# A change to a kernel

A Trainium2 kernel in raw Bass. Each change is traced through the code before it is run; then its result is given, and at the end why.

## The inputs

From the reference program:

~~~python
D_MODEL = 1024
BATCH = 1
SEQ = 2048
DEPTH = 1
DEC_BATCH = 8
DEC_SEQ = 4
PAST_LEN = 16384
PAGE_SIZE = 128
MIX_W = D_MODEL
H_GLA = 4
DV_GLA = MIX_W // 2 // H_GLA
DK_GLA = DV_GLA // 2
GLA_RANK = 16
GLA_TAU = 16.0
H_GDN = 4
DK_GDN = MIX_W // 2 // H_GDN
DV_GDN = DK_GDN
GDN_CONV_W = 4
D_FF = ((8 * D_MODEL // 3) + 127) // 128 * 128
FFN_CONV_W = 3
CHUNK = 32
EPS = 1e-6
GLA_QK = H_GLA * DK_GLA
GLA_V = H_GLA * DV_GLA
GDN_QK = H_GDN * DK_GDN
GDN_V = H_GDN * DV_GDN
GDN_CONV_C = 2 * GDN_QK + GDN_V
IN_SIZES = [GLA_QK, GLA_QK, GLA_V, GLA_V, GLA_RANK, GDN_CONV_C, GDN_V, H_GDN, H_GDN]
N_IN = sum(IN_SIZES)
IN_IDX = list(np.cumsum(IN_SIZES)[:-1].tolist())
kernel_name = "hymba_gla_gdn_convffn_step"
_drawn_inputs = setup_inputs
def setup_inputs(seed: int = 0) -> dict:
    key = jax.random.key(seed)
    ks = jax.random.split(key, 24)
    nrm = jax.random.normal
    f32 = jnp.float32
    dt_min, dt_max = 0.001, 0.1
    dt0 = jnp.exp(jax.random.uniform(ks[13], (DEPTH, H_GDN), f32) * (np.log(dt_max) - np.log(dt_min)) + np.log(dt_min))
    return {
        "x_prompt": nrm(ks[0], (BATCH, SEQ, D_MODEL), f32),
        "x_sample": nrm(ks[1], (DEC_BATCH, DEC_SEQ, D_MODEL), f32),
        "state_gla": 0.3 * nrm(ks[2], (DEPTH, DEC_BATCH, H_GLA, DK_GLA, DV_GLA), f32),
        "state_gdn": 0.1 * nrm(ks[3], (DEPTH, DEC_BATCH, H_GDN, DK_GDN, DV_GDN), f32),
        "state_gdn_conv": nrm(ks[4], (DEPTH, DEC_BATCH, GDN_CONV_W - 1, GDN_CONV_C), f32),
        "state_ffn_conv": nrm(ks[5], (DEPTH, DEC_BATCH, FFN_CONV_W - 1, 2 * D_FF), f32),
        "norm1_g": 1.0 + 0.02 * nrm(ks[6], (DEPTH, D_MODEL), f32),
        "w_in": nrm(ks[7], (DEPTH, D_MODEL, N_IN), f32) * D_MODEL ** -0.5,
        "gla_w_a2": nrm(ks[8], (DEPTH, GLA_RANK, GLA_QK), f32) * GLA_RANK ** -0.5,
        "gla_b_a": 0.1 * nrm(ks[9], (DEPTH, GLA_QK), f32),
        "gla_norm_g": 1.0 + 0.02 * nrm(ks[10], (DEPTH, DV_GLA), f32),
        "gdn_conv_w": nrm(ks[11], (DEPTH, GDN_CONV_W, GDN_CONV_C), f32) * GDN_CONV_W ** -0.5,
        "gdn_a_log": jnp.log(jax.random.uniform(ks[12], (DEPTH, H_GDN), f32, 1.0, 16.0)),
        "gdn_dt_bias": dt0 + jnp.log(-jnp.expm1(-dt0)),
        "gdn_norm_g": 1.0 + 0.02 * nrm(ks[14], (DEPTH, DV_GDN), f32),
        "w_out": nrm(ks[15], (DEPTH, MIX_W, D_MODEL), f32) * MIX_W ** -0.5,
        "norm2_g": 1.0 + 0.02 * nrm(ks[16], (DEPTH, D_MODEL), f32),
        "w_up": nrm(ks[17], (DEPTH, D_MODEL, 2 * D_FF), f32) * D_MODEL ** -0.5,
        "ffn_conv_w": nrm(ks[18], (DEPTH, FFN_CONV_W, 2 * D_FF), f32) * FFN_CONV_W ** -0.5,
        "w_down": nrm(ks[19], (DEPTH, D_FF, D_MODEL), f32) * D_FF ** -0.5,
        "norm_f_g": 1.0 + 0.02 * nrm(ks[20], (D_MODEL,), f32),
    }
def setup_inputs(seed=0):
    import zlib
    import numpy as np
    out = dict(_drawn_inputs(seed))
    spreads = {}
    factors = {'gla_norm_g': 6.229, 'gdn_norm_g': 7.196, 'norm2_g': 2.864, 'norm_f_g': 2.95}
    for name, (base, spread) in spreads.items():
        noise = np.random.default_rng([zlib.crc32(name.encode()), seed]).standard_normal(out[name].shape)
        drawn = base * np.exp(spread * noise) if base else spread * noise
        out[name] = __import__('jax').numpy.asarray(drawn.astype(out[name].dtype))
    for name, factor in factors.items():
        out[name] = (out[name] * factor).astype(out[name].dtype)
    return out
~~~

## The kernel

This version passes the check below. Parts that the changes do not touch are left out, as marked.

~~~python
import math
from contextlib import ExitStack
from functools import partial
from itertools import product as every
import concourse.bass as bass
from concourse import mybir
F32 = mybir.dt.float32
I32 = mybir.dt.int32
ALU = mybir.AluOpType
ACT = mybir.ActivationFunctionType
AX_X = mybir.AxisListType.X
D = 1024
T = 2048
NB, TS = 8, 4
S = NB * TS
C = 128
TILES = T // C
KT = D // C
# ... lines 19 to 22 left out
CT = QKV // C
NIN = 3608
GROUPS = 8
PARTS = 4 * GROUPS
GW = NIN // GROUPS
O_QA, O_VA, O_GA, O_LOW, O_QKV, O_Z, O_BETA, O_DEC = 0, 512, 1024, 1536, 1552, 3088, 3600, 3604
EPS = 1e-6
ABS_BITS = 0x7FFFFFFF
SPANS = [64, 32, 16, 8, 4, 2, 1]
NL = len(SPANS)
SAMPLE_LEVELS = [NL - 2, NL - 1]
E_LAST, E_ZERO = NL, NL + 1
LN_AND_EXP = "natural_log_exp_and_others"
NE = NL + 2
ROUND = 3
ROUNDS = (NL + ROUND) // ROUND
# ... lines 39 to 46 stand in the diff
X_PARTS = ((0, 0, B11), (1, 0, B21), (0, 1, T3), (1, 1, B22))
N0 = 256
def early(arena):
    xb = arena[:, A_X:A_X + 7 * 4 * 528].rearrange("p (b k n) -> p b k n", b=7, k=4)
    wu = arena[:, A_WU:A_WU + 2 * KT * C].rearrange("p (e k c) -> p e k c", e=2, k=KT)
    cwt = arena[:, A_TAPS:A_TAPS + 2 * FT * 19].rearrange("p (c r) -> p c r", r=19)
    return xb, wu, cwt
def sample_states(arena):
    return [arena[:, at:at + n * NB * DV].rearrange("p (h b v) -> p h b v", h=n, b=NB) for at, n in ((0, 2), (4096, H))]
def mixers(nc, arena, s_states_out, x_prompt, x_sample, x_t, state_gla, state_gdn, state_conv, norm1_g, w_in, w_a2, b_a,
           gla_g, conv_w, a_log, dt_bias, gdn_g, w_out, norm2_g, resid, hn_t,
           gla_p, gdn_p, conv_p, conv_s, w_up, ffn_taps):
    with ExitStack() as ctx:
        def sb(name, shape, dt=F32):
            return ctx.enter_context(nc.sbuf_tensor(name, shape, dt))
        bank = [ctx.enter_context(nc.psum_tensor(f"mixer_bank{i}", [C, 512], F32)) for i in range(8)]
        w = arena[:, :].rearrange("p (k n) -> p k n", k=KT)
        ident = sb("ident", [C, C])
# ... lines 65 to 72 left out
        g1 = sb("g1", [C, KT])
        g2 = sb("g2", [C, KT])
# ... lines 75 to 83 left out
        xc = sb("xc", [C, KT, C])
# ... lines 85 to 87 left out
        hs = yo[:, :].rearrange("p (k i) -> p k i", k=KT)
# ... lines 89 to 95 left out
        hnt = sb("hnt", [C, KT, C])
# ... lines 97 to 115 left out
        junk = cx[:, 0:KT, 3:3 + C]
        cv = sb("cv", [C, CT, C])
        th = sb("th", [C, CT, C])
# ... lines 119 to 127 left out
        qe_, ex_, th_ = (v[:].rearrange("p l g i -> p (l g i)") if v is not th else
                         v[:].rearrange("p c i -> p (c i)") for v in (qe, ex, th))
# ... lines 130 to 136 left out
        osq = [cv[:, 8:12, :], kb]
# ... lines 138 to 142 left out
        def after_w(at_, n, *dims):
            v = arena[:, at_:at_ + n]
            names = " ".join("abc"[:len(dims)])
            return v.rearrange(f"p ({names}) -> p {names}", **dict(zip("abc", dims)))
        hs_gla, hs_gdn = sample_states(arena)
# ... lines 148 to 150 left out
        mk_gdn = arena[:, 2048:3072].rearrange("p (b v) -> p b v", b=NB)
        mv_gla = [v.rearrange("p (b v) -> p b v", v=DV) for v in
                  (hnt[0:S, :, :].rearrange("p k i -> p (k i)"), xt[0:S, :], arena[0:S, 3072:4096],
                   arena[0:S, A_MV_GLA:A_MV_GLA + 512],
# ... lines 155 to 162 left out
        xb, wu0, cwt = early(arena)
        taken = []
        def sem(name):
            taken.append(ctx.enter_context(nc.semaphore(name)))
            return taken[-1]
# ... lines 168 to 324 left out
        def level_out(a, l, e, N):
            n = N // 2 if l < NL else N
            c0 = 128 * (a % ROUND) if l < NL else 256
            return bank[5 + 2 * e][0:N, c0:c0 + 2 * (64 if l < NL else 128)]\
# ... lines 329 to 340 left out
        def _(sp):
# ... lines 342 to 345 left out
            for half, loaded in enumerate((s_w_half, s_w_loaded[0])):
                ks = slice(half * KT // 2, (half + 1) * KT // 2)
# ... lines 348 to 369 left out
            def wo_chunk(j, i):
                e, k = divmod(i % 16, KT)
# ... lines 372 to 414 left out
            sp.dma_start(xc[:, :, 0:S], x_columns[:, :, T:T + S]).then_inc(s_xc_loaded, 16)
# ... lines 416 to 434 left out
            for g in range(2):
                for half, part, slot in X_PARTS:
                    c0 = 2 * N0 * g + N0 * part
                    sp.dma_start(xb[:, slot, :, g * N0:(g + 1) * N0],
                                 hn_out[:, half * KT // 2:(half + 1) * KT // 2, c0:c0 + N0])\
# ... lines 440 to 481 left out
            sp.dma_start(resid[T:T + S, :], yo[0:S, :]).then_inc(s_resid_stored, 16)
            sp.wait_ge(s_hs_made, YT)
            sp.dma_start(hn_out[:, :, T:T + S], hs[:, :, 0:S]).then_inc(s_states_out, 16)
# ... lines 485 to 492 left out
        def _(gp):
            gp.memset(ident[:, :], 0.0).then_inc(s_ident_made, 1)
            gp.wait_ge(s_ident_made, 1)
            gp.affine_select(out=ident[:, :], in_=ident[:, :], compare_op=ALU.not_equal, fill=1.0, base=0,
# ... lines 497 to 527 left out
            gp.tensor_tensor(incl_s[:, :], ident[0:S, 0:S], level[0:S, la_, 0:S], ALU.add)\
# ... lines 529 to 569 left out
            def difference(out, a, b):
                for k in range(KT // 2):
# ... lines 572 to 575 left out
            difference(b[T1], b[T3], b[B11]).then_inc(s_early_step, 1)
# ... lines 577 to 584 left out
        def _(pe):
            def project(m, part, N):
# ... lines 587 to 600 left out
                for k in range(quarter * KT // 4, (quarter + 1) * KT // 4):
                    x = pe.matmul(bank[ring(g)][0:N, 0:GW], hnt[:, k, 0:N], w[:, k, g * GW:(g + 1) * GW],
                                  start=(k == 0), stop=(k == KT - 1))
                if quarter == 3:
                    x.then_inc(s_proj_done, 1)
            def project_sample(part):
                m = TILES + 1
                if part >= 2 * KT:
                    return
                r, k = divmod(part, KT)
# ... lines 611 to 613 left out
                if part == KT:
                    pe.wait_ge(s_out_out, 2 * m - 4)
                for g in range(4):
                    c0 = (4 * r + g) * GW
                    x = pe.matmul(bank[1 - r][S * g:S * g + S, 0:GW], hnt[:, k, 0:S], w[:, k, c0:c0 + GW],
                                  start=(k == 0), stop=(k == KT - 1))
                if k == KT - 1:
                    x.then_inc(s_proj_done, 4)
            def project_out(t, part, N, banks_free):
# ... lines 623 to 628 left out
                for k in range(quarter * KT // 4, (quarter + 1) * KT // 4):
                    i = 8 * e + k
                    pe.wait_ge(s_wo_loaded[i % 4], 64 * (t - 1) + 16 * (i // 4 + 1))
                    pe.matmul(bank[e if t == TILES else 0][0:N, :], mixt[k // H][:, k % H, 0:N], wo[i % 4][:, :],
                              start=(k == 0), stop=(k == KT - 1)).then_inc(s_wo_used, 1)
            def project_sample_out(first, last):
                for i in range(first, last):
# ... lines 636 to 642 left out
                    for half in range(2):
                        r = slice(S * (2 * e + half), S * (2 * e + half) + S)
                        x = pe.matmul(bank[0][r, 0:256], mixt[k // H][:, k % H, 0:S],
                                      chunk[:, 256 * half:256 * half + 256], start=(k == 0), stop=(k == KT - 1))
                    x.then_inc(s_wo_used, 1)
            def y_turn(t, N, half):
                if half == 0:
                    pe.wait_ge(s_yn_made, t)
                for k in range(4):
                    c0 = (4 * half + k) * C
                    x = pe.transpose(heads(half)[:, k, 0:N], yn[0:N, c0:c0 + C], ident[0:N, 0:N])
                x.then_inc((s_y_half_turned, s_y_turned)[half], 1)
            def turn_heads(t, N):
# ... lines 656 to 658 left out
                for g in range(4):
                    x = pe.transpose(heads(2)[:, g, 0:N], proj[0:N, g * C:(g + 1) * C], ident[0:N, 0:N])
# ... lines 661 to 663 left out
                pe.transpose(bank[6][0:RANK, 0:N], proj[0:N, O_LOW:O_LOW + RANK], ident[0:N, 0:N])\
                    .then_inc(s_turned, 1)
            def mixer(t, n, sample, fill, turn_y, following):
# ... lines 667 to 671 left out
                for p in range(3):
                    if p == 2:
                        pe.wait_ge(s_mix_out, 2 * t)
                    for g in range(4):
                        c0 = O_QKV + (4 * p + g) * C
                        x = pe.transpose(heads(3 + p)[:, g, 0:N], proj[0:N, c0:c0 + C], ident[0:N, 0:N])
# ... lines 678 to 728 left out
                for p in range(2):
# ... lines 730 to 733 left out
                    else:
                        x = pe.matmul(bank[3 + p][:, :], ones[:, :],
                                      th[:, 4 * p:4 * p + 4, :].rearrange("p h i -> p (h i)"),
# ... lines 737 to 740 left out
                for g in range(2):
                    x = pe.transpose(bank[6][0:N, 256 + g * C:256 + (g + 1) * C], kl[:, g, 0:N], ident[:, :])
                x.then_inc(s_kl_turned, 1)
                pe.wait_ge(s_norm_ln, n)
                for h in range(H):
                    x = pe.transpose(heads(4)[0:N, h, :], cv[:, 8 + h, 0:N], ident[:, :])
# ... lines 747 to 778 left out
                for h in range(H):
                    x = pe.transpose(heads(3)[0:N, h, :], cv[:, 4 + h, 0:N], ident[:, :])
                x.then_inc(s_k_turned, 1)
                for h in range(H):
                    x = pe.matmul(heads(5)[0:N, h, 0:N], cv[:, 4 + h, 0:N], cv[:, 4 + h, 0:N],
                                  start=True, stop=True)
                x.then_inc(s_kk_done, 1)
                for h in range(H):
                    x = pe.matmul(heads(7)[0:N, h, 0:N], cv[:, 4 + h, 0:N], cv[:, h, 0:N],
# ... lines 788 to 798 left out
                def turn_mixed(g):
# ... lines 800 to 802 left out
                    for h in range(H):
                        x = pe.transpose(heads(7 - 2 * g)[:, h, 0:N], osq[g][0:N, h, :], ident[0:N, 0:N])
# ... lines 805 to 815 left out
                for a, l in enumerate(reversed(levels)):
# ... lines 817 to 823 left out
                    for h in range(H):
                        if a:
                            x = block_products(a, l, heads(5)[0:N, h], ltm[0:N, h], xi[0:N, h], 0, N)
                        else:
                            x = pe.transpose(heads(5)[0:N, h, 0:N], ltm[0:N, h, 0:N], ident[0:N, 0:N])
                    x.then_inc(s_p_done, 1)
                    if a == NL - 1:
                        for h in range(H):
                            x = pe.transpose(heads(4)[0:N, h, 0:N], xi[0:N, h, 0:N], ident[0:N, 0:N])
# ... lines 833 to 855 left out
                    for h in range(H):
                        if a:
                            x = block_products(a, l, heads(4)[0:N, h], new[0:N, h], xit[0:N, h], 1, N)
                        else:
                            x = pe.transpose(heads(4)[0:N, h, 0:N], new[0:N, h, 0:N], ident[0:N, 0:N])
# ... lines 861 to 921 left out
                for h in range(H):
# ... lines 923 to 925 left out
                    pe.matmul(heads(3)[0:N, h, :], cv[:, h, 0:N], hgdn[:, h, :], start=True, stop=False)
# ... lines 927 to 957 left out
            for part in range(PARTS):
# ... lines 959 to 964 left out
                if part == 8:
                    pe.wait_ge(s_taps_loaded, 16 * 6)
                    for p in range(3):
                        for g in range(4):
                            x = pe.transpose(heads(5 + p)[:, g, 0:28], taps[p][0:28, g * C:(g + 1) * C],
                                             ident[0:28, 0:28])
# ... lines 971 to 1011 left out
        def _(act):
            act.preload_act_table_set(LN_AND_EXP)
            def front_norm(m, N, steps):
                if 0 in steps:
                    act.wait_ge(s_x_loaded, 16 * m)
                    act.activation(junk[0:N, :, :], xt[0:N, :].rearrange("p (k i) -> p k i", k=KT),
# ... lines 1018 to 1031 left out
            def y_square(t, N):
                act.wait_ge(s_out_out, 2 * t)
                act.activation(junk[0:N, :, :], yo[0:N, :].rearrange("p (k i) -> p k i", k=KT), ACT.Square,
# ... lines 1035 to 1046 left out
            def mixer(t, n, sample, out, fill, front):
# ... lines 1048 to 1051 left out
                act.copy(lowt[:, 0:N], bank[6][0:RANK, 0:N]).then_inc(s_low_out, 1)
# ... lines 1053 to 1055 left out
                for p in range(3):
                    act.wait_ge(s_turned, 5 * t + 3 + p)
                    if sample:
                        for g in range(4):
                            x = act.copy(cx_s[p][:, g, :].rearrange("p (b i) -> p b i", b=NB)[:, :, 3:7],
                                         heads(3 + p)[:, g, 0:S].rearrange("p (b i) -> p b i", b=NB))
                    else:
                        x = act.copy(cx[:, 4 * p:4 * p + 4, 3:3 + C], heads(3 + p))
# ... lines 1064 to 1083 left out
                act.copy(qka[:, 2:4, 0:N], heads(2)[:, 2:4, 0:N]).then_inc(s_qka_out, 1)
                act.wait_ge(s_proj_out, n * GROUPS)
                act.wait_ge(s_o_gated, 2 * t)
                for g, c0 in enumerate((O_GA, O_Z)):
                    act.activation(gate[0:N, g, :, :], proj[0:N, c0:c0 + H * DV]
# ... lines 1089 to 1125 left out
                tq = th_s if sample else th
                act.activation(tq[:, :, 0:N], cv[:, :, 0:N], ACT.Tanh, scale=0.5).then_inc(s_conv_tanh, 1)
                act.wait_ge(s_conv_silu, n)
                act.activation(tq[:, 0:8, 0:N], cv[:, 0:8, 0:N], ACT.Square).then_inc(s_conv_sq, 1)
# ... lines 1130 to 1150 left out
                act.copy(ked[0:N, :], bank[6][0:N, 256:512]).then_inc(s_ked_out, 1)
# ... lines 1152 to 1207 left out
                if sample:
                    for h in range(H):
                        x = act.copy(uu[0:S, h, :], strip(2, h))
                    x.then_inc(s_u_out, 1)
                    act.copy(uu_s, bank[2][:, 0:DV]).then_inc(s_us_out, 1)
                else:
                    act.copy(uu[0:N, :, :], heads(2)[0:N, :, :]).then_inc(s_u_out, 1)
# ... lines 1215 to 1227 left out
            for g in range(GROUPS):
                evacuate(1, g, C)
                if g == 1:
                    for p in range(3):
                        act.wait_ge(s_cw_turned, p + 1)
                        act.copy(cw[:, 4 * p:4 * p + 4, :], heads(5 + p)[:, :, 0:28]).then_inc(s_cw_out, 1)
# ... lines 1234 to 1247 left out
            def last_fill(g):
# ... lines 1249 to 1260 left out
                for i in range(4):
                    r, c0 = slice(S * i, S * i + S), (first + i) * GW
                    act.activation(proj[0:S, c0:c0 + GW], bank[1 - first // 4][r, 0:GW], ACT.Identity,
# ... lines 1264 to 1275 left out
        def _(dve):
            def front_out(m, N):
                dve.wait_ge(s_xc_loaded, 16 * m)
                dve.wait_ge(s_proj_done, GROUPS * (m - 1))
                dve.tensor_tensor(hnt[:, :, 0:N], xc[:, :, 0:N], g1[:, :].unsqueeze(2).to_broadcast([C, KT, N]),
# ... lines 1281 to 1307 left out
            def mixer(t, n, sample, out, front):
# ... lines 1309 to 1320 left out
                def turn_levels(first, last):
                    for a, l in list(enumerate(levels + [NL]))[first:last]:
# ... lines 1323 to 1325 left out
                        for e in range(2):
# ... lines 1327 to 1332 left out
                            else:
                                msk = ident[0:N, 0:N].bitcast(I32).unsqueeze(1)
                                x = dve.copy_predicated(out, msk.to_broadcast([N, 2, N]), new)
                        x.then_inc(s_at_level, 1)
                def conv_tap(tap):
                    if tap:
                        dve.wait_ge(s_tap, 4 * t + tap)
                    for c in range(CT):
                        if sample:
                            src = cx_s[c // 4][:, c % 4, :].rearrange("p (b i) -> p b i", b=NB)[:, :, tap:tap + TS]
                            dst = cv[:, c, 0:S].rearrange("p (b i) -> p b i", b=NB)
                        else:
                            src, dst = cx[:, c, tap:tap + C], cv[:, c, :]
# ... lines 1346 to 1426 left out
                for g, c0 in enumerate((O_GA, O_Z)):
                    dve.wait_ge(s_gates_tanh, 3 * t + g + 1)
                    dve.scalar_tensor_tensor(out=gate[0:N, g, :, :].rearrange("p h v -> p (h v)"),
                                             in0=gate[0:N, g, :, :].rearrange("p h v -> p (h v)"), scalar=1.0,
                                             in1=proj[0:N, c0:c0 + H * DV], op0=ALU.add, op1=ALU.mult)\
# ... lines 1432 to 1442 left out
                tq = th_s if sample else th
                dve.wait_ge(s_conv_tanh, n)
                for p in range(3):
                    x = dve.scalar_tensor_tensor(out=cv[:, 4 * p:4 * p + 4, 0:N],
                                                 in0=tq[:, 4 * p:4 * p + 4, 0:N], scalar=1.0,
                                                 in1=cv[:, 4 * p:4 * p + 4, 0:N], op0=ALU.add, op1=ALU.mult)
# ... lines 1449 to 1475 left out
                for p in range(2):
                    x = dve.tensor_tensor(cv[:, 4 * p:4 * p + 4, 0:N], cv[:, 4 * p:4 * p + 4, 0:N],
# ... lines 1478 to 1509 left out
                dve.tensor_tensor(cv[:, 0:4, 0:N], cv[:, 0:4, 0:N], egrow[:, :, 0:N], ALU.mult)\
# ... lines 1511 to 1540 left out
                unit = ident[0:N, 0:N].unsqueeze(1).to_broadcast([N, H, N])
                for a, l in enumerate(reversed(levels)):
# ... lines 1543 to 1551 left out
                    product = packed(heads(5)[0:N, :, 0:N // 2], l) if a else blocks(heads(5)[0:N, :, 0:N], l, 0)
                    dve.tensor_tensor(blocks(new, l, 0), product,
# ... lines 1554 to 1599 left out
                if sample:
                    dve.wait_ge(s_qg_made, n)
                    for h in range(H):
                        x = dve.tensor_tensor(mq_gdn[:, h, :, :], cols_s[:, :, :],
                                              cv[:, h, 0:S].unsqueeze(1).to_broadcast([C, NB, S]), ALU.mult)
# ... lines 1605 to 1682 left out
            dve.wait_ge(s_hn_out, TILES + 1)
            for p in range(3):
                x = dve.tensor_copy(cx_s[p].rearrange("p c (b i) -> p c b i", b=NB)[:, :, :, 0:3],
                                    cw[:, 4 * p:4 * p + 4, 4:28].rearrange("p c (b i) -> p c b i", b=NB))
            x.then_inc(s_sample_halo, 1)
            mixer(TILES - 1, TILES, False, True, lambda: None)
            mixer(TILES, TILES + 1, True, True, lambda: None)
    return range(taken[0].num, taken[-1].num + 1)
def mlp(nc, arena, s_states_out, w_up, w_down, norm_f_g, resid, hn_t, y_p, y_s, ffn_p, ffn_s,
        gla_s, gdn_s):
# ... lines 1693 to 1699 stand in the diff
        CLOSING = (16, 18)
        Q0 = (0, OUTS[0] * (PAIRS - 1) + CLOSING[0])
        ORDER = (0, 1, 4, 5, 2, 6, 3, 7)
        PW = T // 2 + S
        HK = KT // 2
        S1, S2, S3, S4 = range(4)
        bank = [ctx.enter_context(nc.psum_tensor(f"mlp_bank{i}", [C, 512], F32)) for i in range(8)]
        run_bank, p_bank, q_bank = bank[0:2], bank[2], bank[3]
        acc = sb("acc", [C, 7, 4, 512])
        y_sample = (arena[0:S, 8320:8832], arena[0:S, 7808:8320])
        act_ = [arena[:, i * PW:(i + 1) * PW] for i in range(4)]
        act_sums = arena[:, 4224:5760].rearrange("p (i n) -> p i n", i=3)
        wd_sums = arena[:, 5760:7808].rearrange("p (i n) -> p i n", i=4)
# ... lines 1713 to 1719 stand in the diff
        wd_last = [wu[1][:, i, :, :].rearrange("p k n -> p (k n)") for i in range(2)]
        ws = [sb(f"ws{i}", [C, 4, HK, C]) for i in range(2)]
        raw = [[sb(f"raw{i}{e}", [C, 2 + PW]) for e in range(2)] for i in range(2)]
# ... lines 1723 to 1730 stand in the diff
        f_ss, f_ln, f_rs = (sb(x, [C, YT]) for x in ("f_ss", "f_ln", "f_rs"))
        f_half = [sb(f"f_half{e}", [C, 1]) for e in range(2)]
        eps = sb("eps_mlp", [C, 1])
        def sem(name):
            return ctx.enter_context(nc.semaphore(name))
        def y_tile(t):
            return acc[:, 1 + t // 4 * 2:3 + t // 4 * 2, t % 4, :]
        def half_acc(t, e, N):
            return y_sample[e] if t == 8 else acc[0:N, 1 + t // 4 * 2 + e, t % 4, :]
        def first_out(ps, i):
            return Q0[ps] + OUTS[ps] * i
        s_ident_made = sem("ident_made")
        s_fold_made = sem("fold_made")
        s_parts_cleared = sem("parts_cleared")
        s_acc_loaded = sem("acc_loaded")
        s_acc_step = sem("acc_step")
        s_acc_ready = sem("acc_ready")
# ... lines 1748 to 1754 stand in the diff
        s_x1_made = sem("x1_made")
        s_wu_loaded = [sem("wu_loaded0"), sem("wu_loaded1")]
        s_ws_step = sem("ws_step")
        s_ws_made = sem("ws_made")
        s_first_step = sem("first_step")
        s_first_made = sem("first_made")
        s_wd_loaded = sem("wd_loaded")
        s_gf_loaded = sem("gf_loaded")
        s_last_loaded = sem("last_loaded")
        s_m1, s_m2, s_m3, s_m4, s_m5, s_m6, s_m7 = (sem(f"product{i}") for i in range(1, 8))
        s_m1_out = sem("m1_out")
        s_u2_out = sem("u2_out")
        s_u3_out = sem("u3_out")
        s_c21_out = sem("c21_out")
# ... lines 1769 to 1794 left out
        def group(ps, f, j):
            return J0[ps] + PASSES[ps][1] * f + j
        def fixed(f, k):
            return isinstance(f, int) and f < k
        def two_before(ps, f):
            if fixed(f, 2):
                return 0 if ps == 0 else 2 * (FT - 1 + f)
            return J0[ps] + PASSES[ps][1] * (f - 1)
        def sums(engine, p, s_step, step, s_made):
            a11, a12 = wu[p][:, 0, 0:HK, :], wu[p][:, 0, HK:KT, :]
            a21, a22 = wu[p][:, 1, 0:HK, :], wu[p][:, 1, HK:KT, :]
# ... lines 1806 to 1813 left out
        def _(sp):
            def x_blocks(ps):
                t0, G, N, _, _ = PASSES[ps]
                src = hn_t.rearrange("(k p) n -> p k n", p=C)
                sp.wait_ge(s_m3, J0[ps])
                for g in range(G):
                    for half, part, slot in X_PARTS:
                        c0 = t0 + 2 * N * g + N * part
                        sp.dma_start(xb[:, slot, :, g * N:(g + 1) * N],
                                     src[:, half * HK:(half + 1) * HK, c0:c0 + N]).then_inc(s_x_in[g], 16)
            def up(ps, f, p):
                if two_before(ps, f) is not 0:
                    sp.wait_ge(s_m3, two_before(ps, f))
                for e in range(2):
                    sp.dma_start(wu[p][:, e, :, :], w_up.rearrange("(k p) n -> p k n", p=C)
                                 [:, :, bass.ds(e * DFF + f * C, C)]).then_inc(s_wu_loaded[p], 16)
# ... lines 1830 to 1834 left out
            def start(ps):
# ... lines 1836 to 1838 left out
                for b in range(4):
                    rows = slice(ps * T // 2 + b // 2 * 512, ps * T // 2 + b // 2 * 512 + 512)
# ... lines 1841 to 1843 left out
                if ps:
                    for e in range(2):
                        sp.dma_start(y_parts[64 * e:64 * e + S, :], resid[T:T + S, e * 512:e * 512 + 512])\
                            .then_inc(s_acc_loaded, 16)
            def loop(ps):
                up(ps, 3, 1)
                with sp.Fori(2, PAIRS) as i:
                    up(ps, sp.snap(2 * i), 0)
                    up(ps, sp.snap(2 * i + 1), 1)
                    down(ps, sp.snap(i - 1))
                if ps == 0:
                    up(1, 0, 0)
# ... lines 1856 to 1863 left out
            def stores(ps, first, last):
                for k, t in list(enumerate(ORDER))[first:last]:
                    sp.wait_ge(s_f_out, 8 * ps + k + 1)
                    r0 = ps * T // 2 + t * C
                    sp.dma_start(y_p[r0:r0 + C, :].rearrange("p (e d) -> p e d", e=2), y_tile(t)).then_inc(s_y_stored, 16)
            up(0, 1, 1)
            hs_gla, hs_gdn = sample_states(arena)
# ... lines 1871 to 1877 left out
            up(0, 2, 0)
# ... lines 1879 to 1882 left out
            up(1, 1, 1)
            up(1, 2, 0)
# ... lines 1885 to 1903 left out
        def _(pe):
            def product(out, left, slot, ps, g, first):
                N = PASSES[ps][2]
                for k in range(HK):
                    x = pe.matmul(out[:, 0:N], left[:, k, :], xb[:, slot, k, g * N:(g + 1) * N],
                                  start=first and k == 0, stop=k == HK - 1,
                                  skip_group_check=not first)
                return x
            def m1(ps, f, p, g):
                J = group(ps, f, g)
                if not (fixed(f, 1) and ps == 0):
# ... lines 1915 to 1921 stand in the diff
                    pe.wait_ge(s_wu_loaded[p], 16 * (f + p) + 16 * FT * ps)
# ... lines 1923 to 1929 stand in the diff
                        pe.wait_ge(s_p_added, J)
                    product(p_bank, a12, B21, ps, g, True).then_inc(s_m2, 1)
                    if fixed(f, 1) and ps:
                        pe.wait_ge(s_xt_made, g + 1)
                    elif fixed(f, 1) and g == 1:
                        pe.wait_ge(s_x1_made, 1)
                    if g == 0 and fixed(f, 1) and ps == 0:
                        pe.wait_ge(s_first_made, 1)
                    elif g == 0:
                        pe.wait_ge(s_ws_made, FT * ps + f)
                    pe.wait_ge(s_m1_out, J + 1)
                    product(run, ws[p][:, S2, :, :], T2, ps, g, False).then_inc(s_m6, 1)
                    if not (fixed(f, 1) and ps == 0 and g == 0):
                        pe.wait_ge(s_q2_added, J)
                    product(q_bank, ws[p][:, S1, :, :], T1, ps, g, True).then_inc(s_m5, 1)
                    pe.wait_ge(s_u2_out, J + 1)
                    product(run, ws[p][:, S3, :, :], T3, ps, g, False).then_inc(s_m7, 1)
                    if g + 1 < G:
                        m1(ps, f, p, g + 1)
                    else:
                        fill()
                    pe.wait_ge(s_u3_out, J + 1)
                    product(run, a22, T4, ps, g, False).then_inc(s_m4, 1)
                    pe.wait_ge(s_q1_added, J + 1)
                    product(q_bank, ws[p][:, S4, :, :], B22, ps, g, False).then_inc(s_m3, 1)
# ... lines 1955 to 1962 left out
            def down(ps, i, p, half, first, last):
                a0, a1 = act_[2 * p], act_[2 * p + 1]
                if first == 0 and half == 0:
                    pe.wait_ge(s_act_made, group(ps, 2 * i + 1, PASSES[ps][1]))
# ... lines 1967 to 1978 left out
                if ps and half and last >= 14:
                    bank_free(ps, i, 28)
                    for e in range(2):
                        for j in range(2):
                            r = slice(64 * e + S * j, 64 * e + S * j + S)
                            x = pe.matmul(bank[4][r, :], act_[2 * p + j][:, T // 2:T // 2 + S],
# ... lines 1985 to 1993 left out
            def turn_tails(r):
# ... lines 1995 to 1999 left out
                for c in range(6):
                    x = pe.transpose(bank[r % 2 * 2 + c // 4][0:2 * FT, c % 4 * C:c % 4 * C + C], tails[:, 6 * r + c, :],
                                     ident[:, :])
                x.then_inc(s_tails_turned, 1)
            def close(ps):
# ... lines 2005 to 2007 left out
                for k, t in enumerate(ORDER + (8,) * ps):
                    if k == 2:
                        pe.wait_ge(s_act_made, group(ps, FT - 1, PASSES[ps][1]))
# ... lines 2011 to 2019 left out
            def pair(ps, i, p):
                up(ps, 2 * i if isinstance(i, int) else pe.snap(2 * i), 0, lambda: down(ps, i - 1, 1 - p, 0, 0, 2))
                down(ps, i - 1, 1 - p, 0, 2, 14)
                up(ps, 2 * i + 1 if isinstance(i, int) else pe.snap(2 * i + 1), 1,
                   lambda: down(ps, i - 1, 1 - p, 1, 0, 2))
                down(ps, i - 1, 1 - p, 1, 2, 14)
            for ps in range(2):
                up(ps, 0, 0, lambda: None)
                up(ps, 1, 1, lambda: None)
                pair(ps, 1, 1)
                for i in range(2, PAIRS - 1):
                    pair(ps, i, i % 2)
                pair(ps, PAIRS - 1, 0)
                close(ps)
        @block.scalar
        def _(act):
            def m1_out(ps, f, p, g):
                N = PASSES[ps][2]
                c0 = 2 + 2 * N * g
                J = group(ps, f, g)
                if g == 0 and two_before(ps, f) is not 0:
# ... lines 2041 to 2047 stand in the diff
                c0 = 2 * N * g
                sample = ps == 1 and g == G - 1
                n = 2 * N - S if sample else 2 * N
                if g == 0:
                    act.wait_ge(s_cf_made, 2 * (FT * ps + f + 1))
                if not (fixed(f, 1) and ps == 0 and g == 0):
                    act.wait_ge(s_act_made, J)
                act.wait_ge(s_q1_added, J + 1)
                act.wait_ge(s_c21_out, J + 1)
                for e in (1, 0):
                    if e == 0:
                        act.wait_ge(s_q2_added, J + 1)
                    act.activation(cv[e][:, 0:n], raw[p][e][:, c0:c0 + n], ACT.Identity, scale=cf[p][:, e, 0:1])\
                        .then_inc(s_first_taps, 1)
                if sample:
                    act.wait_ge(s_raws_made, f + 1)
                    for e in range(2):
                        act.activation(cv[e][:, n:n + S].rearrange("p (b i) -> p b i", b=NB), raws[p][e][:, :, 0:TS],
                                       ACT.Identity, scale=cf[p][:, e, 0:1]).then_inc(s_first_taps, 1)
            def tanh(ps, f, g):
                n = 2 * PASSES[ps][2]
                J = group(ps, f, g)
                act.wait_ge(s_mtap, 4 * J + 2)
                if not (fixed(f, 1) and ps == 0 and g == 0):
                    act.wait_ge(s_act_made, J)
                act.activation(th[:, 0:n], cv[0][:, 0:n], ACT.Tanh, scale=0.5).then_inc(s_mtanh, 1)
            def up(ps, f, p):
# ... lines 2075 to 2081 stand in the diff
                        if not fixed(f, 1):
                            tanh(ps, f - 1, G - 1)
                    act.wait_ge(s_m6, J + 1)
                    act.copy(raw[p][0][:, c0 + N:c0 + 2 * N], run[:, 0:N]).then_inc(s_u2_out, 1)
                    act.wait_ge(s_m7, J + 1)
                    act.copy(raw[p][1][:, c0 + N:c0 + 2 * N], run[:, 0:N]).then_inc(s_u3_out, 1)
                    if g + 1 < G:
                        m1_out(ps, f, p, g + 1)
                    act.wait_ge(s_m4, J + 1)
                    act.copy(raw[p][1][:, c0:c0 + N], run[:, 0:N]).then_inc(s_c21_out, 1)
                    first_taps(ps, f, p, g)
                    if g + 1 < G:
                        tanh(ps, f, g)
            for ps in range(2):
                up(ps, 0, 0)
                up(ps, 1, 1)
                for f in range(2, FT):
                    up(ps, f, f % 2)
                tanh(ps, FT - 1, PASSES[ps][1] - 1)
                act.preload_act_table_set(LN_AND_EXP)
                act.wait_ge(s_tails_kept, FT * ps + FT - 1)
                for k, t in enumerate(ORDER + (8,) * ps):
# ... lines 2104 to 2106 left out
                    if t == 8:
                        for e in range(2):
                            x = act.activation(raw[0][e][0:N, 2:514], y_sample[e], ACT.Square,
                                               accum_out=f_half[e][0:N, :])
                    else:
                        x = act.activation(raw[0][1][0:N, 2:2 + D].rearrange("p (e d) -> p e d", e=2),
# ... lines 2113 to 2122 left out
                    if ps and k in (2, 4, 6):
                        r = k // 2 - 1
                        act.wait_ge(s_tails_turned, r + 1)
                        for b in range(2):
                            n = 4 - 2 * b
                            x = act.copy(tailt[:, 6 * r + 4 * b:6 * r + 4 * b + n, :],
# ... lines 2129 to 2131 left out
        def _(gp):
            def difference(out, a, b):
                for k in range(HK):
                    x = gp.tensor_tensor(out[:, k, :], a[:, k, :], b[:, k, :], ALU.subtract)
                return x
            def x_sums(ps):
                _, G, N, _, _ = PASSES[ps]
                gp.wait_ge(s_act_made, J0[ps])
                for g in range(G):
# ... lines 2141 to 2144 left out
                    gp.wait_ge(s_x_in[g], 64)
                    difference(b[T1], b[T3], b[B11]).then_inc(s_xt_step, 1)
# ... lines 2147 to 2151 left out
            def first_x_sums():
                b = [xb[:, i, :, N0:2 * N0] for i in range(7)]
                gp.tensor_tensor(b[T1], b[T3], b[B11], ALU.subtract).then_inc(s_x1_step, 1)
# ... lines 2155 to 2164 left out
            def taps(ps, f, p):
# ... lines 2166 to 2174 left out
                for e in range(2):
                    if ps:
                        gp.tensor_copy(raw[p][e][:, 0:2].unsqueeze(1), halo[:, e, bass.ds(f, 1), :])
                    x = gp.tensor_copy(raws[p][e][:, :, 0:2], cf[p][:, e, 3:19].rearrange("p (b r) -> p b r", b=NB))
                x.then_inc(s_cf_made, 1)
            def keep(ps, f, p):
                G = PASSES[ps][1]
# ... lines 2182 to 2185 left out
                if ps == 0:
                    for e in range(2):
                        x = gp.tensor_copy(halo[:, e, bass.ds(f, 1), :], raw[p][e][:, T // 2:T // 2 + 2].unsqueeze(1))
                    x.then_inc(s_tails_kept, 1)
                    return
                for e in range(2):
                    x = gp.tensor_copy(raws[p][e][:, :, 2:2 + TS],
                                       raw[p][e][:, 2 + T // 2:2 + PW].rearrange("p (b i) -> p b i", b=NB))
# ... lines 2194 to 2196 left out
                for e in range(2):
                    c = slice(e * FT, e * FT + FT)
                    gp.tensor_copy(tails[:, 0:2, c][:, :, bass.ds(f, 1)], raw[p][e][:, T // 2:T // 2 + 2].unsqueeze(2))
# ... lines 2200 to 2224 left out
            gp.memset(ident[:, :], 0.0).then_inc(s_ident_made, 1)
            gp.wait_ge(s_ident_made, 1)
            gp.affine_select(out=ident[:, :], in_=ident[:, :], compare_op=ALU.not_equal, fill=1.0, base=0,
# ... lines 2228 to 2230 left out
            halves = ident[:, :].rearrange("p (e j i) -> p e j i", e=2, j=2)
# ... lines 2232 to 2247 left out
        def _(dve):
            def add(ps, f, p, g, between=(), behind=()):
                N = PASSES[ps][2]
                J = group(ps, f, g)
                c0 = 2 + 2 * N * g
                dve.wait_ge(s_m2, J + 1)
                dve.wait_ge(s_m1_out, J + 1)
                v = raw[p][0][:, c0:c0 + N]
# ... lines 2256 to 2260 left out
                v = raw[p][1][:, c0 + N:c0 + 2 * N]
# ... lines 2262 to 2266 left out
                v = raw[p][0][:, c0 + N:c0 + 2 * N]
                dve.tensor_tensor(v, v, q_bank[:, 0:N], ALU.add).then_inc(s_q2_added, 1)
            def act_parts(ps, i, p):
# ... lines 2270 to 2272 left out
                dve.wait_ge(s_act_made, group(ps, 2 * i + 1, PASSES[ps][1]))
# ... lines 2274 to 2294 left out
            def conv(ps, f, p, g, a, i):
                _, G, N, _, _ = PASSES[ps]
                J = group(ps, f, g)
                c0 = 2 * N * g
# ... lines 2299 to 2306 left out
                for e in range(2):
                    if e:
                        dve.wait_ge(s_c21_out, J + 1)
                    for tap in (1, 2):
# ... lines 2311 to 2313 left out
                        parts = [(cv[e][:, 0:n], raw[p][e][:, c0 + tap:c0 + tap + n])]
                        if sample:
                            parts.append((cv[e][:, n:n + S].rearrange("p (b i) -> p b i", b=NB),
# ... lines 2317 to 2322 left out
                dve.scalar_tensor_tensor(out=cv[0][:, 0:2 * N], in0=th[:, 0:2 * N], scalar=1.0,
                                         in1=cv[0][:, 0:2 * N], op0=ALU.add, op1=ALU.mult).then_inc(s_msilu, 1)
# ... lines 2325 to 2330 left out
                dve.scalar_tensor_tensor(out=act_[a][:, c0:c0 + 2 * N], in0=cv[0][:, 0:2 * N], scalar=0.5,
                                         in1=cv[1][:, 0:2 * N], op0=ALU.mult, op1=ALU.mult)\
                    .then_inc(s_act_made, 1)
            def up(ps, i, p, e, parts=()):
                f = 2 * i + e if isinstance(i, int) else dve.snap(2 * i + e)
                G = PASSES[ps][1]
                for g in range(G):
                    add(ps, f, e, g, *(parts[g] if g < len(parts) else ()))
                    if g + 1 < G:
                        conv(ps, f, e, g, 2 * p + e, i)
                return lambda: conv(ps, f, e, G - 1, 2 * p + e, i)
# ... lines 2342 to 2347 left out
                    if o % 14 == 0 and not (fixed(i, 1) and ps == 0 and o == 0):
                        dve.wait_ge(s_y_added, n + o)
                    dve.tensor_tensor(v, v, bank[4 + o % 4][:, :], ALU.add).then_inc(s_y_added, 1)
            def combine(ps, n, q0, q1, steps):
                v = [None] + [acc[:, m, q0:q1, :] for m in range(7)]
                n += 21 * ps
                for k in steps:
                    to, by, done = ((6, 1, 0), (2, 1, 0), (7, 6, 1), (6, 5, 3), (3, 6, 4), (4, 7, 3), (5, 7, 4))[k]
                    if k == 0:
                        dve.wait_ge(s_y_added, first_out(ps, PAIRS - 2) + 14 * (q0 // 2 + 1))
                    if done:
# ... lines 2359 to 2365 stand in the diff
                N = S if t == 8 else C
                K = 8 * ps + k
                dve.wait_ge(s_f_rsed, K + 1)
                dve.wait_ge(s_gf_loaded, 16 * (ps + 1))
                if t == 8:
                    for e in range(2):
                        x = dve.scalar_tensor_tensor(out=y_sample[e], in0=y_sample[e], scalar=f_rs[0:N, K:K + 1],
                                                     in1=gf[0:N, e, :], op0=ALU.mult, op1=ALU.mult)
                else:
                    x = dve.scalar_tensor_tensor(out=y_tile(t), in0=y_tile(t), scalar=f_rs[:, K:K + 1], in1=gf,
                                                 op0=ALU.mult, op1=ALU.mult)
# ... lines 2377 to 2403 left out
            def finish_parts(ks):
                parts = [(partial(finish, 0, k, ORDER[k]),) for k in ks]
                return [parts[2 * g:2 * g + 2] for g in range(len(parts) // 2)]
            def pair(ps, i, p):
                act_part, (first, second) = (partial(act_parts, ps, i - 1, 1 - p),), weight_parts(ps, i - 1)
                last = up(ps, i, p, 0, (((), act_part), (first, second)))
# ... lines 2410 to 2413 left out
                closing = fixed(i, PAIRS) and i == PAIRS - 1
                last = up(ps, i, p, 1, combine_parts(ps) if closing else ())
                down(ps, i - 1, 1)
                last()
            sums(dve, 0, s_first_step, 0, s_first_made)
            dve.memset(eps[:, :], EPS)
            dve.memset(f_ss[:, :], 1.0)
            for i in range(2):
                for e in range(2):
                    x = dve.memset(raw[i][e][:, 0:2], 0.0)
# ... lines 2424 to 2431 stand in the diff
                pair(ps, PAIRS - 1, 0)
                close(ps)
def hybrid_layer(nc, x_prompt, x_sample, x_t, state_gla, state_gdn, state_gdn_conv,
                 norm1_g, w_in, gla_w_a2, gla_b_a, gla_norm_g, gdn_conv_w, gdn_a_log, gdn_dt_bias,
                 gdn_norm_g, w_out, norm2_g, w_up, ffn_taps, w_down, norm_f_g,
                 y_p, y_s, gla_p, gdn_p, conv_p, ffn_p, gla_s, gdn_s, conv_s, ffn_s):
    resid = nc.dram_tensor("resid", (T + S, D), F32, kind="Internal").ap()
    hn_t = nc.dram_tensor("hn_t", (D, T + S), F32, kind="Internal").ap()
    xp, xs = x_prompt[0], x_sample.rearrange("b t d -> (b t) d")
    with nc.sbuf_tensor("arena", [C, KT * NIN], F32) as arena, nc.semaphore("states_out") as s_states_out:
        spent = mixers(nc, arena, s_states_out, xp, xs, x_t,
# ... lines 2443 to 2452 left out
        mlp(nc, arena, s_states_out, w_up[0], w_down[0], norm_f_g,
# ... lines 2454 to 2459 left out
_OUTS = [(1, T, D), (NB, TS, D), (1, 1, H, DKA, DV), (1, 1, H, DV, DV), (1, 1, 3, QKV),
         (1, 1, 2, 2 * DFF), (1, NB, H, DKA, DV), (1, NB, H, DV, DV), (1, NB, 3, QKV),
         (1, NB, 2, 2 * DFF)]
def kernel(**inputs):
# ... lines 2464 to 2470 left out
    laid = dict(inputs, ffn_taps=rows.reshape(19, 2 * FT, C).transpose(2, 1, 0),
                x_t=_np.concatenate([inputs["x_prompt"][0], inputs["x_sample"].reshape(S, D)]).T)
# ... lines 2473 to 2482 left out
~~~

## The check

Each version is built for the chip and then run in the instruction-level simulator with its race detector on. The run must end, and the outputs must be finite and agree with the reference within bounds. A version can fail by a data race, a semaphore race, a deadlock, NaN or inf, wrong values, a read of memory that it has not written, or a refusal by the build. The simulator fills memory that was never written with NaN and refuses most reads of bytes that still belong to an earlier tile.

## Change 1, to the kernel above

~~~diff
--- before.py
+++ after.py
@@ -39,8 +39,7 @@
 DFF = 2816
 FT = DFF // C
 ALL = T + S
-UB = 5
-UW = ALL // UB
+UW = T // 4 + S // 2
 YT = TILES + 1
 A_MQ_GLA, A_MV_GLA, A_TAPS, A_WU, A_X = 9216, 10240, 10752, 11588, 14080
 B11, B21, B22, T1, T2, T3, T4 = range(7)
@@ -1693,7 +1692,7 @@
     with ExitStack() as ctx:
         def sb(name, shape, dt=F32):
             return ctx.enter_context(nc.sbuf_tensor(name, shape, dt))
-        PASSES = ((0, 2, 256, 0, 8), (T // 2, 3, 176, 8, 9))
+        PASSES = ((0, 2, 256, 0, 8), (T // 2, 2, 264, 8, 9))
         J0 = (0, 2 * FT)
         PAIRS = FT // 2
         OUTS = (28, 29)
@@ -1713,7 +1712,7 @@
         wd = [arena[:, 8320 + i * D:8320 + (i + 1) * D] for i in range(2)]
         gf = act_sums[:, 0:2, :]
         xb, wu0, cwt = early(arena)
-        ident = sb("ident_mlp", [C, C])
+        ident = arena[:, A_WU + 2 * KT * C:A_WU + 2 * KT * C + C]
         y_parts = sb("y_parts", [C, 512])
         fold = arena[:, 10368:10368 + 2 * S].rearrange("p (e i) -> p e i", e=2)
         wu = [wu0, sb("wu1", [C, 2, KT, C])]
@@ -1723,8 +1722,8 @@
         raws = [[sb(f"raws{i}{e}", [C, NB, 2 + TS]) for e in range(2)] for i in range(2)]
         halo = sb("halo", [C, 2, FT, 2])
         cf = [sb(f"cf{i}", [C, 2, 19]) for i in range(2)]
-        cv = [sb(f"mcv{e}", [C, 512]) for e in range(2)]
-        th = sb("mth", [C, 512])
+        cv = [sb(f"mcv{e}", [C, UW]) for e in range(2)]
+        th = sb("mth", [C, UW])
         tails = sb("tails", [C, 2 + 2 * NB, 2 * FT])
         tailt = xb[:, :, :, :].rearrange("p b k n -> p (b k n)")[0:2 * FT, 0:(2 + 2 * NB) * C]\
             .rearrange("p (r c) -> p r c", c=C)
@@ -1748,7 +1747,7 @@
         s_combined = sem("combined")
         s_sums_step = sem("sums_step")
         s_down_sums = sem("down_sums")
-        s_x_in = [sem(f"x_in_group{g}") for g in range(3)]
+        s_x_in = [sem(f"x_in_group{g}") for g in range(2)]
         s_xt_made = sem("xt_made")
         s_xt_step = sem("xt_step")
         s_x1_step = sem("x1_step")
@@ -1915,7 +1914,7 @@
                     pe.wait_ge(s_c21_out, J - 1)
                 if fixed(f, 1) and ps:
                     pe.wait_ge(s_x_in[g], 64)
-                product(run_bank[(p * ps + g) % 2], wu[p][:, 0, 0:HK, :], B11, ps, g, True).then_inc(s_m1, 1)
+                product(run_bank[g % 2], wu[p][:, 0, 0:HK, :], B11, ps, g, True).then_inc(s_m1, 1)
             def up(ps, f, p, fill):
                 G = PASSES[ps][1]
                 if not (fixed(f, 1) and ps == 0):
@@ -1923,7 +1922,7 @@
                 a12, a22 = wu[p][:, 0, HK:KT, :], wu[p][:, 1, HK:KT, :]
                 for g in range(G):
                     J = group(ps, f, g)
-                    run = run_bank[(p * ps + g) % 2]
+                    run = run_bank[g % 2]
                     if g == 0:
                         m1(ps, f, p, g)
                     if not (fixed(f, 1) and ps == 0 and g == 0):
@@ -2041,7 +2040,7 @@
                     act.wait_ge(s_act_made, two_before(ps, f))
                     act.wait_ge(s_tails_kept, FT * ps + f - 1)
                 act.wait_ge(s_m1, J + 1)
-                act.copy(raw[p][0][:, c0:c0 + N], run_bank[(p * ps + g) % 2][:, 0:N]).then_inc(s_m1_out, 1)
+                act.copy(raw[p][0][:, c0:c0 + N], run_bank[g % 2][:, 0:N]).then_inc(s_m1_out, 1)
             def first_taps(ps, f, p, g):
                 _, G, N, _, _ = PASSES[ps]
                 J = group(ps, f, g)
@@ -2075,7 +2074,7 @@
                 _, G, N, _, _ = PASSES[ps]
                 for g in range(G):
                     J = group(ps, f, g)
-                    run = run_bank[(p * ps + g) % 2]
+                    run = run_bank[g % 2]
                     c0 = 2 + 2 * N * g
                     if g == 0:
                         m1_out(ps, f, p, 0)
@@ -2359,7 +2358,7 @@
                         dve.wait_ge(s_combined, n + done)
                     dve.tensor_tensor(v[to], v[to], v[by], ALU.add).then_inc(s_combined, 1)
             def combine_parts(ps):
-                cuts = ((0, 1, 3, 5, 7), (0, 1, 2, 3, 4, 5, 7))[ps]
+                cuts = (0, 1, 3, 5, 7)
                 parts = [(partial(combine, ps, 0, 0, 2, range(a, b)),) for a, b in zip(cuts, cuts[1:])]
                 return [(parts[2 * g], parts[2 * g + 1]) for g in range(PASSES[ps][1])]
             def finish(ps, k, t):
@@ -2424,8 +2423,8 @@
             x.then_inc(s_zeros_made, 1)
             dve.wait_ge(s_zeros_made, 1)
             for ps in range(2):
-                up(ps, 0, 0, 0, finish_parts(range(0, 6)) if ps else ())()
-                up(ps, 0, 0, 1, finish_parts(range(6, 8)) if ps else ())()
+                up(ps, 0, 0, 0, finish_parts(range(0, 4)) if ps else ())()
+                up(ps, 0, 0, 1, finish_parts(range(4, 8)) if ps else ())()
                 pair(ps, 1, 1)
                 for i in range(2, PAIRS - 1):
                     pair(ps, i, i % 2)
~~~

### Trace

1. The hunks, in order.
 - `UB` goes; `UW` becomes 2048/4 + 32/2 = 528.
 - `PASSES[1]` goes from 3 groups of N=176 to 2 of N=264.
 - The MLP `ident` moves from its own tensor into `arena` at `A_WU + 2*KT*C`.
 - `cv` and `th` widen from 512 to 528 columns.
 - `s_x_in` shrinks from 3 semaphores to 2.
 - The run-bank index becomes `g % 2` in four places (PE `m1`, PE `up`, ACT `m1_out`, ACT `up`).
 - `combine_parts` uses one cut list for both passes.
 - The pass-0 finishes, interleaved into pass 1, split 4 + 4 rather than 6 + 2.

2. Constants. `UB` has no remaining printed use, and `UW` sizes only `cv` and `th`. Left-out lines could name either; none is printed, so nothing rests on them.

3. Geometry of pass 1. The covered width is 2·N·G = 2·264·2 = 1056, equal to `PW = T // 2 + S`. Each `xb` slot row holds G·N = 528 columns, exactly the `n=528` of `early`. The column starts `c0 = t0 + 2 * N * g + N * part` are 1024, 1288, 1552 and 1816, the last ending at 2080 = T+S. `raw` starts at 2 + 528g: 2..530, then 530..1058, which is its full width of `2 + PW`. Nothing runs past an end.

4. Does one PSUM bank hold a group? 264 fp32 are 1056 B of the 2048 B bank, and a matmul's 512-column limit is respected. The Trainium skill's PSUM page says a `first_mm` clears the whole bank's bits. `product(..., True)` starts each run bank once per group, and m6, m7 and m4 then add to the same columns 0..263. No second group opens in that bank meanwhile, provided step 5 closes.

5. Run-bank reuse. Pass 1 begins at J=44. Groups 44, 45, 46, 47 take banks 0, 1, 0, 1, so group J reuses the bank of J−2. `m1` waits `pe.wait_ge(s_c21_out, J - 1)`, meaning J−1 groups (0..J−2) have made their last copy from the run bank. At J=46 the wait is 45, so group 44 is out. At the pass boundary, J=44 waits 43, covering group 42 on bank 0, while group 43 sits on bank 1. Last trip: J=87 waits 86 and uses bank 1, last held by 85. ACT uses the same expression in both `m1_out` and `up`, so producer and consumer name the same bank. For p=1 the former `(p*ps+g)%2` would have put f=1,g=0 on bank 1 straight after f=0,g=1 on bank 1, so dropping `p*ps` is required by the even G.

6. Could the early `m1(ps, f, p, g + 1)` collide with ACT still reading group g? Group 45 writes bank 1 while ACT copies bank 0, a different bank. Within one bank, m6 waits `s_m1_out`, m7 waits `s_u2_out` and m4 waits `s_u3_out`. Each write follows the copy that precedes it.

7. Semaphore counts built from G. `J0[1]` is 2·FT = 44, which is pass 0's group total and does not depend on the new G. `two_before(1, 2)` = 44 + 2·1 = 46: groups 44 and 45 of f=0 are done before `wu[0]` is reloaded. `two_before(1, 1)` = 44 is pass 0's f=21. The last, f=21, gives 44 + 2·20 = 84, after f=19's group 83. `s_x_in[g]` gets 4 parts × 16 = 64 for g=0 and 1, matching `pe.wait_ge(s_x_in[g], 64)`. Two semaphores suffice because `g` is only 0 or 1 in pass 1; pass 0 does not use them in the printed code.

8. Sample tail. In the last group n = 528 − 32 = 496. `cv[e][:, 496:528]` needs width 528, which the new `cv` has; at 512 it would have overrun. `tanh` and the silu step use 0:528 in `th`, also 528 wide. The sample columns in `raw` start at 2 + T//2 = 1026 = 530 + 496, the slice `keep` copies. The waits on `s_first_taps` in `conv` are left out; ACT still posts 2 per group plus 2 per f, so any count in J and f is unaffected.

9. The new place of `ident`: 11588 + 2048 = 13636 to 13764. Printed MLP residents of the arena are:
 - `act_` 0..4224
 - `act_sums` to 5760
 - `wd_sums` to 7808
 - `y_sample` 7808..8832
 - `wd` 8320..10368
 - `fold` to 10432
 - `cwt` 10752..11588
 - `wu0` 11588..13636
 - `xb` from 14080

 The gap 13636..14080 is 444 columns and `ident` takes 128. `tailt` lies in `xb`. The allocation lines of the MLP are all on the page, and none enters the gap.

10. Who last wrote those bytes? `w` covers the whole arena in the mixers, and its PE readers belong to the earlier function. The early `wu` and `xb` loads stop at 13636 or begin at 14080. The state stores that cross into the MLP read 0..2048 and 4096..8192. Some mixer views through `after_w` are left out; they are compute operands of the earlier block. `gp.memset(ident[:, :], 0.0)` followed by `gp.wait_ge(s_ident_made, 1)` and `affine_select` writes the new place before any MLP read. A column slice of `arena` is a legal PE operand of 128 partitions, and `.rearrange("p (e j i) ...")` splits its 128 contiguous columns.

11. Space. `cv` and `th` add 3·16·4 = 192 B per partition; removing the tensor frees 512 B. The total falls.

12. Combine pieces. Cuts (0,1,3,5,7) make 4 parts, grouped as 2 entries for `range(PASSES[ps][1])` = 2. Steps 0..6 all run, in order, on DVE. `s_y_added` for the first step is incremented by DVE itself in earlier `down` calls, so no cycle opens there.

13. Finish pieces. `range(0, 4)` gives two entries of two, consumed at g=0 and 1; `range(4, 8)` likewise. All eight finishes run before `pair(1, 1, 1)`, whose `down` is the first pass-1 addition to `acc`. With the old 6, a third entry would have been dropped by G=2.

14. Can moving finishes 4 and 5 into f=1 hang SP? `stores` waits `s_f_out` ≥ k+1. If stores of k=4 preceded `up(1, 1, 1)` on SP, the f=1 weights would wait on a finish that itself follows f=1's products: a cycle. SP's lines around `up(1, 1, 1)` are left out. After `up(1, 2, 0)`, which waits s_m3 ≥ 46, stores would be harmless, since the f=1 weights are already issued. The printed lines show no cycle.

15. DVE and ACT interleaving. Pass 1 now takes the same g loop as pass 0: add 0, conv 0, add 1, then the deferred `last()`. ACT's `tanh(ps, f, 0)` waits `4 * J + 2`, supplied by conv 0, which DVE issues before add 1. No wait points forward.

16. Weighing. No printed line yields a fault. The riskiest new access is `ident` in the arena gap, closed by 13636 + 128 ≤ `A_X`; next is run-bank reuse, closed by `pe.wait_ge(s_c21_out, J - 1)`. The residual doubt is SP's unseen store order. The forecast is a pass.

Verdict before the run: it passes the check (chance of passing: 86 in 100).

### Result

The version passed the check. It also gave the right result on a Trainium2 chip.

## Why change 1 passed

A near version failed with a data race:

~~~text
PsumBankConflict: PSUM bank conflict (core 0): Activation READ(mlp_bank1) and the earlier PE WRITE(mlp_bank1) both use PSUM bank 1, partitions 0-31, and nothing orders them: the earlier instruction is PE instruction #10183 and engine Activation is only synchronized with PE instructions through #10175.
Prior Instruction I-21659 :  PE Matmult out=[dt.float32@mlp_bank1_set:[[512, 128], [1, 264]]] in=[dt.float32@arena_set+15664:[[28864, 128], [1, 264]], dt.float32@wu1_set+384:[[2048, 128], [1, 128]]] start_tensor_calc=False stop_tensor_calc=True tile_size=(128, 128) tile_position=(0, 0)  update:S[product1]++1
[cut]
~~~

From that version to this one:

~~~diff
--- before.py
+++ after.py
@@ -1915,5 +1915,5 @@
                 if fixed(f, 1) and ps:
                     pe.wait_ge(s_x_in[g], 64)
-                product(run_bank[(p * ps + g) % 2], wu[p][:, 0, 0:HK, :], B11, ps, g, True).then_inc(s_m1, 1)
+                product(run_bank[g % 2], wu[p][:, 0, 0:HK, :], B11, ps, g, True).then_inc(s_m1, 1)
             def up(ps, f, p, fill):
                 G = PASSES[ps][1]
@@ -1923,5 +1923,5 @@
                 for g in range(G):
                     J = group(ps, f, g)
-                    run = run_bank[(p * ps + g) % 2]
+                    run = run_bank[g % 2]
                     if g == 0:
                         m1(ps, f, p, g)
@@ -2041,5 +2041,5 @@
                     act.wait_ge(s_tails_kept, FT * ps + f - 1)
                 act.wait_ge(s_m1, J + 1)
-                act.copy(raw[p][0][:, c0:c0 + N], run_bank[(p * ps + g) % 2][:, 0:N]).then_inc(s_m1_out, 1)
+                act.copy(raw[p][0][:, c0:c0 + N], run_bank[g % 2][:, 0:N]).then_inc(s_m1_out, 1)
             def first_taps(ps, f, p, g):
                 _, G, N, _, _ = PASSES[ps]
@@ -2075,5 +2075,5 @@
                 for g in range(G):
                     J = group(ps, f, g)
-                    run = run_bank[(p * ps + g) % 2]
+                    run = run_bank[g % 2]
                     c0 = 2 + 2 * N * g
                     if g == 0:
~~~

The riskiest place is the run bank. `m1` waits only `pe.wait_ge(s_c21_out, J - 1)`, so ACT may still be copying group J−1. The wait is enough only if groups J−1 and J use different banks. The code's rule is therefore strict alternation. The Trainium skill's PSUM page says why it matters: two engines on one bank × quadrant at once collide.

With G=2, `run_bank[g % 2]` gives 0, 1, 0, 1, so group J reuses the bank of J−2, which the wait covers.

The near version kept `(p * ps + g) % 2`. That alternated for G=3 (0, 1, 0, then 1, 0, 1). For G=2 it gives 0, 1, then 1, 0. Group 46 (f=1, g=0) takes bank 1 after waiting for 45 groups, while group 45 is also on bank 1.

The message fits. Its write has moving offset 15664 = 14080 + 3·528 (slot B11, k=3, g=0), weights `wu1` + 384 and `product1`: the last matmul of an odd-f `m1`. ACT is ordered through #10175. The eight PE instructions after it match four of `m3` and four of `m1`, so the unnamed read is likely group 45's `s_c21_out` copy after `m4`. The four edited lines put producer and reader on `g % 2`.

The trace in hindsight. The forecast was right. Step 5 decided it: the wait covers groups up to J−2, and dropping `p*ps` is "required by the even G", which is the near version's race.

Step 9's "The allocation lines of the MLP are all on the page" cannot be checked, since lines inside `mlp` after `s_c21_out` are left out; its arena sums recount correctly. Step 10's mixer views and step 14's store order also rest on left-out lines.

The result settles those doubts for the run made: no overlap with the moved `ident` and no SP cycle appeared, and the chip gave the right result.

To carry over. When a loop's group count changes parity, list the bank sequence across the boundary between outer iterations, and check that a wait which leaves the previous group unfinished never meets that group's PSUM bank.
